# A change to a kernel

A Trainium2 kernel in Tile. Each change is traced through the code before it is run; then its result is given, and at the end why.

## The inputs

From the reference program:

~~~python
D_MODEL = 1024
BATCH = 1
SEQ = 512
DEPTH = 1
PLE_DIM = 256
NORM_EPS = 1e-6
DA_HEADS = 4
DA_HEAD_DIM = 64
DA_V_DIM = 2 * DA_HEAD_DIM
DA_QK = DA_HEADS * 2 * DA_HEAD_DIM
DA_WIDTH = DA_HEADS * DA_V_DIM
DA_IN_WIDTH = 2 * DA_QK + DA_WIDTH
ROPE_THETA = 500000.0
ROT_DIM = DA_HEAD_DIM // 4
Q_BLOCK = 128
RW_HEAD = 64
RW_WIDTH = D_MODEL - DA_WIDTH
RW_HEADS = RW_WIDTH // RW_HEAD
DECAY_LORA = 64
AAA_LORA = 64
GATE_LORA = 128
RW_IN_WIDTH = 3 * RW_WIDTH + DECAY_LORA + AAA_LORA + GATE_LORA
RW_GN_EPS = 64e-5
IN_WIDTH = DA_IN_WIDTH + RW_IN_WIDTH
PEER_HEADS = 8
N_KEYS = 128
N_EXPERTS = N_KEYS * N_KEYS
PEER_TOPK = 16
PEER_QDIM = 256
PEER_HALF = PEER_QDIM // 2
TOKEN_BLOCK = 128
kernel_name = "hymba_diffattn_rwkv7_peer_block"
~~~

The reference program's inputs, by name, type and shape:

~~~text
x: float32 [1, 512, 1024]
p: float32 [1, 1, 512, 256]
positions: int32 [1, 512]
norm_mix_g: float32 [1, 1024]
w_in: float32 [1, 1024, 3328]
lam_q1: float32 [1, 64]
lam_k1: float32 [1, 64]
lam_q2: float32 [1, 64]
lam_k2: float32 [1, 64]
da_subln_g: float32 [1, 128]
rw_mu: float32 [1, 1792]
rw_w0: float32 [1, 512]
rw_w_up: float32 [1, 64, 512]
rw_a0: float32 [1, 512]
rw_a_up: float32 [1, 64, 512]
rw_g_up: float32 [1, 128, 512]
rw_k_k: float32 [1, 512]
rw_k_a: float32 [1, 512]
rw_r_k: float32 [1, 8, 64]
rw_ln_g: float32 [1, 512]
rw_ln_b: float32 [1, 512]
w_out: float32 [1, 1024, 1024]
norm_ffn_g: float32 [1, 1024]
peer_w_q: float32 [1, 1024, 2048]
peer_sub_keys: float32 [1, 8, 2, 128, 128]
peer_u: float32 [1, 16384, 1024]
peer_v: float32 [1, 16384, 1024]
norm_ple_g: float32 [1, 1024]
ple_gate_w: float32 [1, 1024, 1024]
ple_proj_w: float32 [1, 256, 1024]
norm_final_g: float32 [1024]
~~~

## The kernel

This version passes the check below. Parts that the changes do not touch are left out, as marked.

~~~python
import math
from contextlib import ExitStack
import numpy as np
import concourse.bass as bass
import concourse.tile as tile
from concourse import mybir
F32 = mybir.dt.float32
F32R = mybir.dt.float32r
F16 = mybir.dt.float16
I32 = mybir.dt.int32
U32 = mybir.dt.uint32
AF = mybir.ActivationFunctionType
OP = mybir.AluOpType
AX = mybir.AxisListType
PSUM = bass.MemoryType.PSUM
T = 512
D = 1024
NB = 4
# ... lines 19 to 37 left out
def bcast_row(ap, n):
    return bass.AP(tensor=ap.tensor, offset=ap.offset, ap=[[0, 128], [1, n]])
def by_row(ap):
    return bass.AP(tensor=ap.tensor, offset=ap.offset, ap=[[512, 4], [2048, 32], [1, 512]])
class Kernel:
# ... lines 43 to 46 left out
    def debug(self, name, src, dst=None):
        if name in self.dbg:
            self.nc.sync.dma_start(self.a[name] if dst is None else dst, src)
# ... lines 50 to 58 left out
    def pool(self, ctx, name, bufs=1, **kw):
        if kw.get("space") != bass.MemoryType.DRAM:
            kw["reuse_waits"] = "tile"
        return ctx.enter_context(self.tc.tile_pool(name=name, bufs=bufs, **kw))
# ... lines 63 to 66 left out
    def rsqrt(self, pool, x, cols, name):
        nc = self.nc
        half = pool.tile([128, cols], F32, name=name + "h")
        nc.vector.tensor_scalar(half, x, -0.5, None, op0=OP.mult)
# ... lines 71 to 73 left out
        nc.vector.tensor_scalar(guess, bits, -1.0, float(0x5F3759DF), op0=OP.mult, op1=OP.add)
        y, t = guess.bitcast(F32), bits.bitcast(F32)
        for _ in range(3):
            nc.vector.tensor_tensor(t, y, half, op=OP.mult)
            nc.vector.tensor_tensor(t, t, y, op=OP.mult)
            nc.vector.scalar_tensor_tensor(y, t, 1.5, y, op0=OP.add, op1=OP.mult)
        return y
    def rstd(self, pool, ss, n, eps, cols=1, name="rs"):
        r = pool.tile([128, cols], F32, name=name + "m")
        self.nc.vector.tensor_scalar(r, ss, 1.0 / n, eps, op0=OP.mult, op1=OP.add)
        return self.rsqrt(pool, r, cols, name)
    def behind(self, i, first):
        self.tc.add_manual_dep(i.ins, first.ins.name, mybir.DependencyInfo(
            mybir.DependencyClass.NoSync, mybir.DependencyReason.DATA), reason="order")
    def squares(self, scr, h, ss):
        self.behind(self.nc.scalar.activation(scr, h, AF.Square, accum_out=ss), self.last_hi)
# ... lines 90 to 93 left out
    def split_later(self, hi, lo, src, eng=None, g=None):
        nc = self.nc
        eng = eng or nc.vector
        if g is not None and eng is nc.gpsimd:
            eng.tensor_scalar(src, src, g, None, op0=OP.mult)
            g = None
        self.last_hi = nc.scalar.activation(hi, src, AF.Copy, **({} if g is None else {"scale": g}))
        def rest():
            if g is None:
# ... lines 103 to 108 left out
    def transpose_split(self, psum, xn, hi, lo, t0=0, k_to=0, tag="tp"):
        nc = self.nc
        nk = xn.shape[1] // 128
        for k0 in range(0, nk, 4):
# ... lines 113 to 116 left out
            d = slice(k_to + k0, k_to + k0 + kn)
            self.split(hi[:, d, t0:t0 + 128], lo[:, d, t0:t0 + 128], ps[:, :kn, :])
    def fetch(self, src, pattern=None):
        raw = self.wp.tile([128, D], F32, name="wraw", tag="raw", bufs=3)
        n = 1
        for x in src.shape[1:]:
            n *= x
        self.nc.sync.dma_start(raw[:, :n] if len(src.shape) == 2 else
                               raw[:, :n].rearrange("p (k n) -> p k n", k=src.shape[1]), src)
        return raw[:, :n]
    def halves_of(self, n):
        whi = self.wp.tile([128, D], F32R, name="whi", tag="hi", bufs=2)
        wlo = self.wp.tile([128, D], F32R, name="wlo", tag="lo", bufs=2)
        return whi[:, :n], wlo[:, :n]
    def halves(self, raw, eng=None):
        whi, wlo = self.halves_of(raw.shape[1])
        self.split(whi, wlo, raw, eng)
        return whi, wlo
    def stream(self, w, c0, n, nk=KC, eng=None, g=None):
        for k in range(0, nk, 2):
            raw = self.fetch(w[k * 128:(k + 2) * 128, c0:c0 + n].rearrange("(k p) n -> p k n", k=2))
            if g is None:
                hi, lo = self.halves(raw, eng)
            else:
                hi, lo = self.halves_of(raw.shape[1])
            for j in range(2):
                s = slice(j * n, (j + 1) * n)
                if g is not None:
                    self.split(hi[:, s], lo[:, s], raw[:, s], eng, g[:, k + j:k + j + 1])
                yield k + j, hi[:, s], lo[:, s]
# ... lines 147 to 149 left out
    def proj_steps(self, psum, hi, lo, w, c0, n, consume, nk=KC, eng=None, g=None, among={}):
        nc = self.nc
        accs = [psum.tile([128, 512], F32, name=f"acc{b}", tag="acc", bufs=4) for b in range(NB)]
        for k, whi, wlo in self.stream(w, c0, n, nk, eng, g):
            for step in among.get(k, ()):
                step()
            for b in range(NB):
                s = slice(b * 128, b * 128 + 128)
# ... lines 158 to 161 left out
            if k < nk - 1:
                yield
        for b in range(NB):
            consume(b, accs[b][:, :n])
        yield
    def resident(self, pool, w, ks, eng=None, g=None):
        out = []
        for k in ks:
            raw = self.fetch(w[k * 128:(k + 1) * 128, :])
            if k < 2:
                hi, lo = self.halves_of(raw.shape[1])
# ... lines 173 to 175 left out
            self.split(hi, lo, raw, eng[k % len(eng)] if eng else None, None if g is None else g[:, k:k + 1])
            out.append((hi, lo))
        return out
    def proj_block(self, psum, hi, lo, w, consume, bufs=4):
        for e in range(2):
            self.proj_parts(psum, [(hi, lo, e)], w, [lambda ps: consume(e, ps)], bufs)
    def proj_parts(self, psum, parts, w, consumers, bufs=4):
        nc = self.nc
        outs = [psum.tile([128, 512], F32, name="accr", tag="acc", bufs=bufs) for _ in parts]
        for k, (whi, wlo) in enumerate(w):
            for o, (hi, lo, e) in zip(outs, parts):
                d = slice(512 * e, 512 * e + 512)
                hk, lk = (x[k // 4][:, k % 4] if isinstance(x, list) else x[:, k] for x in (hi, lo))
                nc.tensor.matmul(o, hk, whi[:, d], start=(k == 0), stop=False)
                nc.tensor.matmul(o, hk, wlo[:, d], start=False, stop=False)
                nc.tensor.matmul(o, lk, whi[:, d], start=False, stop=(k == len(w) - 1))
        for o, consume in zip(outs, consumers):
            consume(o)
    def mixer_consts(self, pool):
        nc, a = self.nc, self.a
        def same_chunk(t, keep_le=None):
            v = t.rearrange("p (c r) -> p c r", c=4)
            nc.gpsimd.affine_select(v, v, pattern=[[-32, 4], [0, 32]], base=0, channel_multiplier=1,
                                    compare_op=OP.is_ge, fill=0.0)
            nc.gpsimd.affine_select(v, v, pattern=[[32, 4], [0, 32]], base=31, channel_multiplier=-1,
                                    compare_op=OP.is_ge, fill=0.0)
            if keep_le == 0:
                nc.gpsimd.affine_select(t, t, pattern=[[1, 128]], base=0, channel_multiplier=-1,
                                        compare_op=OP.is_ge, fill=0.0)
            elif keep_le == 1:
                nc.gpsimd.affine_select(t, t, pattern=[[1, 128]], base=0, channel_multiplier=-1,
                                        compare_op=OP.is_gt, fill=0.0)
            elif keep_le == 2:
                nc.gpsimd.affine_select(t, t, pattern=[[-1, 128]], base=0, channel_multiplier=1,
                                        compare_op=OP.is_gt, fill=0.0)
        self.tri_le = pool.tile([128, 128], F32, name="tri_le")
        nc.gpsimd.memset(self.tri_le, -EXPH)
        same_chunk(self.tri_le, 0)
# ... lines 214 to 223 stand in the diff
                                compare_op=OP.is_ge, fill=0.0)
        nc.gpsimd.affine_select(self.chunk_ind, self.chunk_ind, pattern=[[32, 4]], base=31, channel_multiplier=-1,
                                compare_op=OP.is_ge, fill=0.0)
        causal = pool.tile([128, 128], F32, name="causal")
        nc.gpsimd.memset(causal, 0.0)
        nc.gpsimd.affine_select(causal, causal, pattern=[[-1, 128]], base=0, channel_multiplier=1,
                                compare_op=OP.is_ge, fill=MASK)
        self.causal = pool.tile([128, 128], F32R, name="causal_r")
        nc.gpsimd.tensor_copy(self.causal, causal)
        self.ident_r = pool.tile([128, 128], F32R, name="ident_r")
        nc.gpsimd.tensor_copy(self.ident_r, self.ident)
        self.w_up = pool.tile([65, 512], F32, name="w_up")
        nc.sync.dma_start(self.w_up[0:64, :], a["rw_w_up"])
        nc.sync.dma_start(self.w_up[64:65, :], a["rw_w0"])
        self.a_up = pool.tile([65, 512], F32, name="a_up")
        nc.sync.dma_start(self.a_up[0:64, :], a["rw_a_up"])
        nc.sync.dma_start(self.a_up[64:65, :], a["rw_a0"])
        self.k_k = self.load_bcast(pool, "rw_k_k", 512)
        self.k_a = self.load_bcast(pool, "rw_k_a", 512)
        self.r_k = self.load_bcast(pool, "rw_r_k", 512)
    def late_consts(self, pool):
        nc, a = self.nc, self.a
        self.g_up = pool.tile([128, 512], F32, name="g_up")
# ... lines 247 to 251 left out
    def lambdas(self, pool):
# ... lines 253 to 261 left out
        self.behind(nc.scalar.activation(e, e, AF.Exp), self.last_z)
        self.nlam = pool.tile([128, 1], F32, name="nlam")
        nc.vector.tensor_sub(self.nlam, e[:, 1:2], e[:, 0:1])
        nc.vector.tensor_scalar(self.nlam, self.nlam, -LAM_INIT, None, op0=OP.add)
    def rope_tables(self, pool, tmp):
# ... lines 267 to 277 left out
        nc.vector.tensor_tensor(ang, pf[:, :, None].to_broadcast([128, NB, 8]),
                                freq[:, None, :].to_broadcast([128, NB, 8]), op=OP.mult)
# ... lines 280 to 293 left out
        def reduce(y, name):
            q = f(name + "q")
            nc.vector.tensor_scalar(q, y, 1.0 / (2 * math.pi), MAGIC, op0=OP.mult, op1=OP.add)
            nc.vector.tensor_scalar(q, q, MAGIC, None, op0=OP.subtract)
            for c in P:
                nc.vector.scalar_tensor_tensor(y, q, -c, y, op0=OP.mult, op1=OP.add)
        def high(y, step, name):
            h = f(name)
            m = MAGIC * step
            nc.vector.tensor_scalar(h, y, m, None, op0=OP.add)
# ... lines 304 to 308 left out
        terms = []
        for step, nme in ((2.0 ** 20, "h2"), (2.0 ** 9, "h1")):
            h = high(x0, step, nme)
            c = parts(math.remainder(step, 2 * math.pi), 12)
            y = f(nme + "y")
            nc.vector.tensor_scalar(y, h, c[0] / step, None, op0=OP.mult)
            reduce(y, nme)
            for cc in c[1:]:
                nc.vector.scalar_tensor_tensor(y, h, cc / step, y, op0=OP.mult, op1=OP.add)
            terms.append(y)
        reduce(x0, "x0")
        for y in terms:
            nc.vector.tensor_add(x0, x0, y)
        reduce(x0, "xr")
        self.sin = pool.tile([128, NB, 8], F32, name="sin")
        self.cos = pool.tile([128, NB, 8], F32, name="cos")
        lim = 3.1415925
        nc.vector.tensor_scalar(x0, x0, lim, -lim, op0=OP.min, op1=OP.max)
        self.behind(nc.scalar.activation(self.sin.rearrange("p b j -> p (b j)"), x0, AF.Sin), self.last_z)
        w = f("xw")
        nc.vector.tensor_scalar(x0, x0, math.pi / 2, None, op0=OP.add)
        nc.vector.tensor_scalar(w, x0, math.pi, -2 * math.pi, op0=OP.is_gt, op1=OP.mult)
        nc.vector.tensor_add(x0, x0, w)
# ... lines 332 to 340 stand in the diff
        zt = {}
        mu = self.p2("mu")
        nc.sync.dma_start(mu[:, :n], bcast_row(self.a["rw_mu"][:, g0:g0 + n], n))
        def consume(b, ps):
            zt[b] = self.p2("z")
            self.last_z = nc.scalar.activation(zt[b][:, :n], ps, AF.Copy, scale=rs[:, b:b + 1])
            if b == NB - 1:
                for x in range(NB):
                    shift(x)
        def shift(b):
            z, zp = zt[b], self.p2("zp")
            nc.sync.dma_start(zp[1:113, :n], z[0:112, :n])
            nc.sync.dma_start(zp[113:128, :n], z[112:127, :n])
            if b == 0:
                nc.vector.memset(zp[0:1, :n], 0.0)
            else:
                nc.sync.dma_start(zp[0:1, :n], zt[b - 1][127:128, :n])
            nc.gpsimd.tensor_tensor(zp[:, :n], zp[:, :n], z[:, :n], op=OP.subtract)
            nc.gpsimd.tensor_tensor(zp[:, :n], zp[:, :n], mu[:, :n], op=OP.mult)
            o = alloc()
            nc.gpsimd.tensor_tensor(o, z[:, :n], zp[:, :n], op=OP.add)
            zs[b] = o
        return zs, consume
    def rw_keys(self, k):
        nc, sm, p2 = self.nc, self.small, self.p2
        kk = p2("kk")
        self.behind(nc.vector.tensor_mul(kk, k, self.k_k), self.last_lo)
        sq = p2("ksq")
        self.behind(nc.scalar.activation(sq, kk, AF.Square), self.last_hi)
        nr = sm.tile([128, 8], F32, name="knr")
        nc.vector.tensor_reduce(nr, sq.rearrange("p (h i) -> p h i", h=8), axis=AX.X, op=OP.add)
# ... lines 372 to 374 left out
        nc.vector.tensor_tensor(kk3, kk3, nr[:, :, None].to_broadcast([128, 8, 64]), op=OP.mult)
        return kk
    def rw_prepare(self, b, psum, r, k, v, kk, lx, st):
        nc = self.nc
        ident, sm, p2, p4 = self.ident, self.small, self.p2, self.p4
        st["v"] = v
        nc.sync.dma_start(by_row(self.d_v[b]), v)
        self.behind(nc.scalar.activation(lx[:, 0:64], lx[:, 0:64], AF.Tanh), self.mark)
        self.behind(nc.scalar.activation(lx[:, 128:256], lx[:, 128:256], AF.Sigmoid), self.mark)
# ... lines 384 to 390 left out
        st["lg"] = sm.tile([128, 128], F32, name="lg", bufs=NB)
        nc.vector.tensor_copy(st["lg"], pt[:, 2, :])
        p1 = psum.tile([128, 512], F32, name="plw", tag="mm")
        nc.tensor.matmul(p1, lw[:, 0, :], self.w_up, start=True, stop=True)
        sw = p2("sw")
        nc.scalar.activation(sw, p1, AF.Sigmoid)
        pa = psum.tile([128, 512], F32, name="pla", tag="mm")
        nc.tensor.matmul(pa, lw[:, 1, :], self.a_up, start=True, stop=True)
        aa = p2("aa")
        nc.scalar.activation(aa, pa, AF.Sigmoid)
        pc = psum.tile([128, 512], F32, name="pcum", tag="mm")
        nc.tensor.matmul(pc, self.tri_le, sw, start=True, stop=True)
        e_in, e_inv, e_ex, e_end = p2("e_in"), p2("e_inv"), p2("e_ex"), p2("e_end")
        self.anchor = nc.vector.scalar_tensor_tensor(e_ex, sw, EXPH, pc, op0=OP.mult, op1=OP.add)
# ... lines 405 to 407 left out
        pr = psum.tile([128, 512], F32, name="prem", tag="mm")
        nc.tensor.matmul(pr, self.tri_gt, sw, start=True, stop=True)
        nc.scalar.activation(e_end, pr, AF.Exp)
# ... lines 411 to 413 left out
        st["pc"] = sm.tile([128, 4, 4], F32, name="pcc", bufs=NB)
        nc.scalar.activation(st["pc"], pp, AF.Exp)
        yield
        ka = p2("ka")
        nc.vector.scalar_tensor_tensor(ka, aa, 1.0, self.k_a, op0=OP.subtract, op1=OP.mult)
        k2 = k
        nc.vector.scalar_tensor_tensor(k2, ka, 1.0, k, op0=OP.add, op1=OP.mult)
        al, rt = e_ex, e_in
        nc.vector.scalar_tensor_tensor(al, kk, -1.0, e_ex, op0=OP.mult, op1=OP.mult)
        nc.sync.dma_start(self.d_xg[b][:, 0:512], al)
        nc.vector.tensor_mul(rt, r, e_in)
        self.anchor = nc.vector.tensor_mul(aa, aa, kk)
        yield
        be, kt = p2("be"), p2("kt")
        nc.vector.tensor_mul(be, aa, e_inv)
        nc.vector.tensor_mul(kt, k2, e_inv)
        bon = e_inv
        nc.vector.tensor_mul(bon, r, k2)
        nc.vector.tensor_mul(bon, bon, self.r_k)
        st["bonus"] = sm.tile([128, 8], F32, name="bonus", bufs=NB)
        bh, kh = aa, k2
        nc.vector.tensor_mul(bh, aa, e_end)
        self.anchor = nc.vector.tensor_mul(kh, k2, e_end)
        nc.sync.dma_start(by_row(self.d_bh[b]), bh)
        nc.sync.dma_start(by_row(self.d_kh[b]), kh)
        yield
        nc.vector.tensor_reduce(st["bonus"], bon.rearrange("p (h i) -> p h i", h=8), axis=AX.X, op=OP.add)
        art = p4("art", [128, 4, 2, 128])
        bet, ktt = p2("beT"), p2("ktT")
        st["rtT"] = p2("rtT", [128, 4, 128])
        for src, dst in ((be, bet), (al, art[:, :, 0, :]), (rt, art[:, :, 1, :]), (kt, ktt)):
            pt = psum.tile([128, 4, 128], F32, name="ptr", tag="tp")
            for m in range(4):
                nc.tensor.transpose(pt[:, m, :], src[:, m * 128:(m + 1) * 128], ident)
            if dst is bet or dst is ktt:
                nc.scalar.activation(dst, pt.rearrange("p m t -> p (m t)"), AF.Copy)
            else:
                nc.scalar.activation(dst, pt, AF.Copy)
# ... lines 452 to 491 stand in the diff
        x, pr = (self.p2(y, [128, 16, 32]) for y in ("sol_x", "sol_p"))
        uf, xf = (y.rearrange("p s t -> p (s t)") for y in (u, x))
        nc.gpsimd.memset(x, 0.0)
        for par in range(2):
            q = slice(64 * par, 64 * par + 64)
            nc.sync.dma_start(uf[q], self.ad[half])
            nc.gpsimd.memset(xf[q, par:512:34], 1.0)
# ... lines 499 to 505 stand in the diff
        td = self.td[half]
        for par in range(2):
            dst = bass.AP(tensor=td.tensor, offset=td.offset + 32 * par, ap=[[1024, 64], [64, 16], [1, 32]])
            nc.sync.dma_start(dst, x[64 * par:64 * par + 64])
    def rw_solved(self, b, st, post, psum):
        nc = self.nc
        tt = self.p4("tt", [128, 8, 128])
        nc.gpsimd.memset(tt, 0.0)
        for c in range(4):
            q = slice(32 * c, 32 * c + 32)
            td = self.td[b // 2]
            src = bass.AP(tensor=td.tensor, offset=td.offset + (b % 2 * 32 + c * 8) * 1024,
                          ap=[[32, 32], [1024, 8], [1, 32]])
            nc.sync.dma_start(tt[q, :, 32 * c:32 * c + 32], src)
        xg = self.p4("xg", [128, 2, 512])
        nc.sync.dma_start(xg.rearrange("p x c -> p (x c)"), self.d_xg[b])
        st["bh"], st["yk"] = self.p2("bhr"), self.p2("ykr")
        nc.sync.dma_start(st["bh"], by_row(self.d_bh[b]))
        nc.sync.dma_start(st["yk"], self.d_yk[b])
        st["bk"], st["uv"] = self.p4("bk", [128, 4, 4, 64]), self.p4("uv", [128, 4, 4, 64])
        for par in range(2):
            o = 64 * par
            for dst, x in ((st["bk"][o:o + 32], self.d_bh[b]), (st["bk"][o + 32:o + 64], self.d_kh[b]),
                           (st["uv"][o + 32:o + 64], self.d_v[b])):
                nc.sync.dma_start(dst.rearrange("p c m i -> p (c m) i"), bass.AP(tensor=x.tensor, offset=x.offset + o,
                                                                                 ap=[[2048, 32], [128, 16], [1, 64]]))
        wu = post.tile([128, 2, 8, 64], F32, name="wu", bufs=2)
        for q in range(2):
            ps = psum.tile([128, 4, 2, 64], F32, name="pwu", tag="mm")
            for h in range(4):
                d = slice((4 * q + h) * 64, (4 * q + h) * 64 + 64)
                nc.tensor.matmul(ps[:, h, :, :], tt[:, 4 * q + h, :], xg[:, :, d], start=True, stop=True)
            nc.scalar.activation(wu[:, :, 4 * q:4 * q + 4, :], ps.rearrange("p h x v -> p x h v"), AF.Copy)
        st["wu"] = wu
        for c in range(4):
            for par in range(2):
                nc.sync.dma_start(st["uv"][64 * par:64 * par + 32, c], wu[32 * c:32 * c + 32, 1, par::2, :])
# ... lines 543 to 560 stand in the diff
        st["s"] = []
        s = s_in
        for c in range(4):
            st["s"].append(s)
            if b == NB - 1 and c == 3:
                break
            ps = psum.tile([128, 4, 64], F32, name="pst", tag="tp")
            last = s is None
            for h in range(8):
                m, o = h // 2, 64 * (h % 2)
                nc.tensor.matmul(ps[o:o + 64, m, :], st["bk"][o:o + 64, c, m, :], st["uv"][o:o + 64, c, m, :],
                                 start=(m == 0), stop=last and m == 3, skip_group_check=True)
            new = self.p2("state", [128, 4, 64])
            if s is None:
                nc.vector.tensor_copy(new, ps)
            else:
                for h in range(8):
                    m, o = h // 2, 64 * (h % 2)
                    nc.tensor.matmul(ps[o:o + 64, m, :], st["mt"][o:o + 64, c, m, :], s[o:o + 64, m, :],
                                     start=False, stop=(m == 3), skip_group_check=True)
                nc.vector.tensor_tensor(new, s, st["pc"][:, :, c, None].to_broadcast([128, 4, 64]), op=OP.mult)
                nc.vector.tensor_tensor(new, ps, new, op=OP.add)
            s = new
            yield
        st["after"] = s
    def rw_out(self, b, st, psum, out):
        nc = self.nc
        sm = self.small
        p3 = psum.tile([128, 512], F32, name="plg", tag="mm")
        nc.tensor.matmul(p3, st["lg"], self.g_up, start=True, stop=True)
        g = self.p2("rwg")
        nc.scalar.activation(g, p3, AF.Copy)
        bv = self.p2("bv", [128, 8, 64])
        nc.gpsimd.tensor_tensor(bv, st["v"].rearrange("p (h v) -> p h v", h=8),
                                st["bonus"][:, :, None].to_broadcast([128, 8, 64]), op=OP.mult)
        bvf = bv.rearrange("p h v -> p (h v)")
        nc.gpsimd.tensor_tensor(bvf, bvf, self.ln_b, op=OP.add)
        y = self.p2("y", [128, 8, 64])
# ... lines 599 to 611 stand in the diff
                o, q = slice(64 * par, 64 * par + 64), slice(32 * c, 32 * c + 32)
                nc.tensor.matmul(py[par][q, m, :], st["rp"][o, m, q], s[o, m, :], start=False,
                                 stop=(m == 3), skip_group_check=True)
        for par in range(2):
            nc.vector.tensor_tensor(y[:, par:8:2, :], py[par], yk[:, par:8:2, :], op=OP.add)
        mean = sm.tile([128, 8], F32, name="mean")
        nc.vector.tensor_reduce(mean, y, axis=AX.X, op=OP.add)
        nc.vector.tensor_scalar(mean, mean, 1.0 / 64, None, op0=OP.mult)
        nc.vector.tensor_tensor(y, y, mean[:, :, None].to_broadcast([128, 8, 64]), op=OP.subtract)
        sq = self.p2("ysq", [128, 8, 64])
        nc.scalar.activation(sq, y, AF.Square)
        var = sm.tile([128, 8], F32, name="var")
        nc.vector.tensor_reduce(var, sq, axis=AX.X, op=OP.add)
        r = self.rstd(sm, var, 64, 64e-5, cols=8, name="grs")
        nc.vector.tensor_tensor(y, y, r[:, :, None].to_broadcast([128, 8, 64]), op=OP.mult)
        yf = y.rearrange("p h v -> p (h v)")
        nc.vector.tensor_mul(yf, yf, self.ln_g)
        nc.vector.tensor_add(yf, yf, bvf)
        nc.vector.tensor_mul(out, yf, g)
    def da_prepare(self, b, z, zT, psum):
        nc = self.nc
        v = z.rearrange("p (g d) -> p g d", g=8)
        t1, t2 = v[:, :, 0:8], v[:, :, 8:16]
        cos = self.cos[:, b, None, :].to_broadcast([128, 8, 8])
        sin = self.sin[:, b, None, :].to_broadcast([128, 8, 8])
# ... lines 637 to 642 left out
        nc.vector.tensor_tensor(t2, m[:, 2], m[:, 3], op=OP.add)
# ... lines 644 to 647 left out
        if isinstance(hi, list):
            for i in range(2):
                d = slice(b * 128, b * 128 + 128)
# ... lines 651 to 653 left out
    def da_block(self, b, qT, kT, vs, psum, out):
# ... lines 655 to 658 left out
        st = sm.tile([128, 4, 4], F32, name="sm")
        for h in range(4):
            pq = self.p4("pexp", [128, 2, 512])
            p = [pq[:, 0], pq[:, 1]]
            ps = [psum.tile([128, 512], F32, name="psS", tag="acc", bufs=4) for c in range(2)]
            for i, j in ((0, 0), (0, 1), (1, 0)):
                for c in range(2):
                    o = slice(64 * c, 64 * c + 64)
                    nc.tensor.matmul(ps[c][:, :nk], qT[i][o, h, :], kT[j][h // 2][o, h % 2, :nk],
                                     start=i + j == 0, stop=i == 1)
            for c in range(2):
                nc.tensor.matmul(ps[c][:, b * 128:nk], self.ident_r, self.causal, start=False, stop=True,
                                 skip_group_check=True)
# ... lines 672 to 679 left out
            self.anchor = nc.vector.scalar_tensor_tensor(p[0][:, :nk], p[1][:, :nk], f, p[0][:, :nk], op0=OP.mult, op1=OP.add)
# ... lines 681 to 683 left out
            if h % 2 == 0:
                ah2 = self.p4("ah", [128, 2, 4, 128])
            ah = ah2[:, h % 2]
            nc.scalar.activation(ah[:, :b + 1, :], pt[:, :b + 1, :], AF.Copy)
            av.append(ah)
            yield
        po = psum.tile([128, 4, 128], F32, name="po", tag="acc", bufs=4)
# ... lines 691 to 697 left out
        sq = self.p2("osq", [128, 4, 128])
        nc.scalar.activation(sq, po, AF.Square)
        nc.vector.tensor_reduce(ss, sq, axis=AX.X, op=OP.add)
# ... lines 701 to 707 left out
    def ple_proj(self, psum):
        a = self.a
        w = [self.halves(self.fetch(a["ple_proj_w"][k * 128:(k + 1) * 128, :]), self.nc.gpsimd) for k in range(2)]
        hi, lo = (self.p4(f"p{x}", [128, 2, T], F32R) for x in ("hi", "lo"))
        raw = self.fetch(a["pT"].rearrange("(k p) t -> p k t", k=2))
        self.split(*(x.rearrange("p k t -> p (k t)") for x in (hi, lo)), raw, self.nc.gpsimd)
        yield
        for b in range(NB):
            s = slice(b * 128, b * 128 + 128)
            for e in range(2):
                def eat(ps):
                    o = self.p2("pp")
                    self.nc.scalar.activation(o, ps, AF.Copy)
                    self.nc.sync.dma_start(self.pd[b][:, 512 * e:512 * e + 512], o)
                self.proj_parts(psum, [(hi[:, :, s], lo[:, :, s], e)], w, [eat])
                yield
    def mixers(self, ocat_pool, psum):
        tc, nc, a = self.tc, self.nc, self.a
        w = a["w_in"]
        with ExitStack() as ctx:
            dram = self.pool(ctx, "mx_dram", space=bass.MemoryType.DRAM)
            self.ad = [dram.tile([64, 1024], F32, name=f"ad{i}") for i in range(2)]
            self.td = [dram.tile([64, 1024], F32, name=f"td{i}") for i in range(2)]
            self.d_xg = [dram.tile([128, 1024], F32, name=f"d_xg{b}") for b in range(NB)]
            self.d_bh, self.d_kh, self.d_v, self.d_yk = ([dram.tile([128, 512], F32, name=f"d_{x}{b}") for b in range(NB)]
                                               for x in ("bh", "kh", "v", "yk"))
# ... lines 734 to 742 left out
            self.pages = self.pool(ctx, "mx_pages")
            ssx = cpool.tile([128, NB], F32, name="ss_mix")
            def columns(k):
                xt = self.p4("xt", [128, 2, T])
                nc.sync.dma_start(xt, a["xT"][k * 128:(k + 2) * 128, :].rearrange("(k p) t -> p k t", k=2))
                self.split(hi[:, k:k + 2], lo[:, k:k + 2], xt)
            def square(b):
                x = self.p4("xb")
# ... lines 751 to 754 left out
            p2, p4 = self.p2, self.p4
# ... lines 756 to 760 left out
            for tag, c0, n in (("k", 512, 512), ("l", 1536, 256), ("r", 0, 512), ("v", 1024, 512)):
                z, consume = self.shift_group(rs, (lambda: self.small.tile([128, 256], F32, name="zsl", bufs=NB))
                                              if tag == "l" else (lambda: p2("zs")), c0, n)
# ... lines 764 to 769 left out
            zd, qT, kT, vs = {}, {}, [[p4(f"kT{x}{i}", [128, 2, T], F32R) for i in range(2)]
                                  for x in ("hi", "lo")], {}
            def eat_z(b, ps):
                zd[b] = p2("z")
                nc.scalar.activation(zd[b], ps, AF.Copy, scale=rs[:, b:b + 1])
            def eat_v(b, ps):
                vs[b] = p2("dav")
                nc.scalar.activation(vs[b], ps, AF.Copy, scale=rs[:, b:b + 1])
            sts = [{} for b in range(NB)]
            solve = self.rw_solve(0)
            def projections():
                for i, eat in enumerate((eat_z, eat_z, eat_v)):
                    yield from self.proj_steps(psum, hi, lo, w, 512 * i, 512, eat, g=g)
                    for b in range(NB) if i < 2 else ():
                        if i == 0:
                            qT[b] = [p2(f"qT{x}", [128, 4, 128], F32R) for x in ("hi", "lo")]
                        self.da_prepare(b, zd[b], kT if i else qT[b], psum)
                        if b % DAP == DAP - 1:
                            yield
# ... lines 789 to 805 left out
            def rw():
                s = None
                for b in range(NB):
                    self.rw_solved(b, sts[b], post, psum)
                    yield
                    yield from self.rw_states(b, sts[b], s, psum)
                    s = sts[b]["after"]
                    self.rw_out(b, sts[b], psum, ocat[b][:, 512:1024])
                    yield
            def da():
                for b in range(NB):
                    yield from self.da_block(b, qT[b], kT, vs, psum, ocat[b][:, 0:512])
# ... lines 818 to 837 left out
    def out_proj(self, ocat, first, h, ss, psum):
        nc, a = self.nc, self.a
        with ExitStack() as ctx:
# ... lines 841 to 845 left out
            for b in range(NB):
                T_of[b] = first if b == 0 else [act.tile([128, KC, 128], F32R, name=f"o{x}{b}") for x in ("hi", "lo")]
                self.transpose_split(psum, ocat[b][:, 0:512], *T_of[b], tag="mm")
                self.transpose_split(psum, ocat[b][:, 512:1024], *T_of[b], k_to=4, tag="mm")
                if b == 1:
                    w += self.resident(act, a["w_out"], range(2, KC), (nc.vector, nc.gpsimd))
                def eat(b, e, ps):
                    d = slice(512 * e, 512 * e + 512)
                    nc.vector.tensor_tensor(h[b][:, d], ps, h[b][:, d], op=OP.add)
                    scr = act.tile([128, 512], F32, name="sqo", bufs=2)
# ... lines 856 to 861 left out
    def top16(self, tmp, src, n, vals, idx):
# ... lines 863 to 865 left out
        rest = tmp.tile([128, n], F32, name=f"rest{n}", bufs=2)
# ... lines 867 to 869 left out
    def retrieve(self, hi, lo, pool):
# ... lines 871 to 874 left out
        runs, n = [], 0
# ... lines 876 to 878 left out
        with ExitStack() as ctx:
# ... lines 880 to 882 left out
            keys = qp.tile([128, 16, 128], F32, name="keys", bufs=1)
            nc.sync.dma_start(keys, a["sub_keys"])
            num = qp.tile([128, n], F16, name="num", bufs=1)
            nc.gpsimd.iota(num, pattern=[[1, n]], base=0, channel_multiplier=0,
                           allow_small_or_imprecise_dtypes=True)
            with ExitStack() as c2:
                psum = self.pool(c2, "q_psum", 4, space=PSUM)
                for cg in range(4):
                    accs = [psum.tile([128, 512], F32, name=f"accq{j}", tag="acc") for j in range(4)]
                    for k, whi, wlo in self.stream(a["peer_w_q"], cg * 512, 512, eng=nc.gpsimd if cg else nc.vector):
                        for j in range(4):
                            q = slice(j * 128, j * 128 + 128)
# ... lines 895 to 898 left out
                    for j in range(4):
                        nc.scalar.activation(qT[:, j, :], accs[j], AF.Copy)
# ... lines 901 to 907 left out
            for b in (1, 2, 3, 0):
# ... lines 909 to 911 left out
                nc.vector.tensor_tensor(g, g, mx[:, :, None].to_broadcast([128, 8, 16]), op=OP.subtract)
                nc.scalar.activation(g, g, AF.Exp)
                sm = tmp.tile([128, 8], F32, name="gsm")
                nc.vector.tensor_reduce(sm, g, axis=AX.X, op=OP.add)
                nc.vector.reciprocal(sm, sm)
                nc.vector.tensor_tensor(g, g, sm[:, :, None].to_broadcast([128, 8, 16]), op=OP.mult)
        return ids, best
    def pick(self, b, cg, ps, tmp, num, n, runs, ids, best):
# ... lines 920 to 928 left out
        row = tmp.tile([128, 2, 16], F32, name="srow")
        nc.scalar.activation(row, sf[:, :, 0, :], AF.Copy, scale=float(NKEY))
        cand = tmp.tile([128, 2, n], F32, name="cand")
        cid = tmp.tile([128, 2, n], F32, name="cid")
        for i, ni, nj, at in runs:
            shape = [128, 2, ni, nj]
            nc.vector.tensor_tensor(cand[:, :, at:at + ni * nj].rearrange("p h (i j) -> p h i j", j=nj),
                                    sv[:, :, 0, i:i + ni, None].to_broadcast(shape),
                                    sv[:, :, 1, None, 0:nj].to_broadcast(shape), op=OP.add)
# ... lines 938 to 949 left out
        nc.vector.tensor_copy(p16, pos[:, :, :, None].to_broadcast([128, 2, 16, 2]))
        oh = tmp.tile([128, 2, 16, n], F16, name="oh1")
        for j in range(2):
            nc.vector.tensor_tensor(oh[:, j].rearrange("p k (c d) -> p k c d", d=2),
                                    num.rearrange("p (c d) -> p c d", d=2)[:, None].to_broadcast([128, 16, n // 2, 2]),
                                    p16[:, j, :, None, :].to_broadcast([128, 16, n // 2, 2]), op=OP.is_equal)
        for j in range(2):
            sel = tmp.tile([128, 16, n], F32, name="sel")
            nc.gpsimd.tensor_tensor(sel, oh[:, j], cid[:, j, None, :].to_broadcast([128, 16, n]), op=OP.mult)
            self.sels.append((ids[b][:, 2 * cg + j, :], sel))
    def sum_up(self):
        for x, sel in self.sels:
            self.nc.vector.tensor_reduce(x, sel, axis=AX.X, op=OP.add)
        self.sels = []
    def peer(self, outer, acc0, hdram, rp, hi, lo, xn0, u2, close):
# ... lines 965 to 974 left out
        with ExitStack() as ctx:
            dram = self.pool(ctx, "pe_dram", space=bass.MemoryType.DRAM)
# ... lines 977 to 979 left out
            ahead = [dram.tile([128, NT], F32, name=f"ahead{n}") for n in range(AHEAD)]
# ... lines 981 to 985 left out
            def halves(tick, eng=nc.vector):
                kind, c = tick
                raw = weights[tick]
                weights[tick] = self.halves_of(raw.shape[1])
# ... lines 990 to 992 left out
            def hidden(c, psum, among=()):
                whi, wlo = weights.pop(("H", c))
                ps = psum.tile([128, NT], F32, name="phid", tag="hid")
                for k in range(KC):
                    s = slice(k * 128, k * 128 + 128)
# ... lines 998 to 1002 left out
                if c < AHEAD:
                    g = rp.tile([128, D], F32, name="row", bufs=ROWS)[:, :NT]
                else:
                    g = cp.tile([128, NT], F32, name="gelu", bufs=3)
# ... lines 1007 to 1011 left out
            def recall(c):
                if c < AHEAD:
                    cs[c] = cp.tile([128, NT], F32, name="gelu", bufs=3)
# ... lines 1015 to 1051 left out
            for b in range(1, NB):
                s = slice((b - 1) * 128, b * 128)
# ... lines 1054 to 1056 left out
                it = rp.tile([128, D], F32, name="row", bufs=ROWS)[:, :NT].bitcast(I32)
# ... lines 1058 to 1061 left out
                nc.vector.tensor_copy(ij[:, :, s, :], it[:, 1:3, :, None].to_broadcast([128, 2, 128, 2]))
                g2 = pt[:, 1, :, None].to_broadcast([128, 128, 2])
# ... lines 1064 to 1067 left out
            def gate_hot(grp, q):
# ... lines 1069 to 1071 left out
                s = slice(q * TB, q * TB + TB)
                def spread(v, n):
                    return v[:, s, None, :].to_broadcast([128, TB, n // 2, 2])
                def pairs(x):
                    return x.rearrange("p t (n d) -> p t n d", d=2)
                def count(c0, n):
                    return iot[:, c0:c0 + n].rearrange("p (n d) -> p n d", d=2)[:, None].to_broadcast([128, TB, n // 2, 2])
# ... lines 1079 to 1084 left out
            def gate_dense(grp, at, jj, gi, psum):
                ps = psum.tile([128, TB, GRP], F32, name="pg", tag="g")
# ... lines 1087 to 1090 left out
                nc.scalar.activation(o, ps.rearrange("p t i -> p i t"), AF.Copy)
# ... lines 1092 to 1105 left out
            def combine(c, psum, among=()):
                vhi, vlo = weights.pop(("V", c))
                chi, clo = cs.pop(c)
                for b in range(NB - 1):
                    s = slice(b * 128, b * 128 + 128)
# ... lines 1111 to 1113 left out
                    for lhs, rhs in ((chi, vhi), (chi, vlo), (clo, vhi)):
                        for e in range(2):
                            nc.tensor.matmul(outs[b, e], lhs[:, s], rhs[:, 512 * e:512 * e + 512],
                                             start=(c == 0 and rhs is vhi and lhs is chi),
                                             stop=(c == NKEY - 1 and lhs is clo))
# ... lines 1119 to 1128 left out
            def issue(upto):
                while state["issued"] < min(upto, len(queue)):
# ... lines 1131 to 1134 left out
                    row = rp.tile([128, D], F32, name="row", bufs=ROWS)
                    nc.gpsimd.indirect_dma_start(out=row, out_offset=None, in_=a["peer_u" if kind == "U" else "peer_v"],
                                                 in_offset=bass.IndirectOffsetOnAxis(ap=idx[:, k:k + 1], axis=0))
                    rows[kind, k] = row
            def use():
# ... lines 1140 to 1148 left out
                elif kind == "V":
                    row = rows.pop((kind, k))
                    nc.vector.scalar_tensor_tensor(acc0, row, hid0[:, k:k + 1], acc0, op0=OP.mult, op1=OP.add)
                else:
                    s = slice(k * 16, k * 16 + 16)
# ... lines 1154 to 1164 left out
            with tc.manual_schedule():
# ... lines 1166 to 1175 left out
                for i in range(AHEAD, len(ticks)):
                    kind, n = ticks[i]
                    fetch((ticks + [("T", k) for k in range(3)])[i + 3])
                    if i + 3 >= len(ticks):
                        r = rp.tile([128, D], F32, name="row", bufs=ROWS)
# ... lines 1181 to 1212 left out
        return ph, [acc0] + res, outs, [list(x) for x in zip(*first_T)], g_ple, [weights["T", k] for k in range(3)]
    def tail(self, psum, h, outs, first, g, begun):
        tc, nc, a = self.tc, self.nc, self.a
        with ExitStack() as ctx:
# ... lines 1217 to 1239 left out
            def add(b):
                for e in range(2):
                    d = slice(512 * e, 512 * e + 512)
                    nc.vector.tensor_tensor(h[b][:, d], outs[b - 1, e], h[b][:, d], op=OP.add)
            def squares(b):
                ssb = tmp.tile([128, 1], F32, name="ss")
                nc.scalar.activation(tmp.tile([128, D], F32, name="sqs", bufs=1), h[b], AF.Square, accum_out=ssb)
                self.rms(rs[:, b:b + 1], ssb)
            def part(b, c0, n, ks, order):
                for k in ks:
                    if k == order[0]:
                        accs[b, c0] = psum.tile([128, 512], F32, name="accr", tag=next(banks))[:, :n]
                    o, d = accs[b, c0], slice(c0, c0 + n)
                    hk, lk = (x[k // 4][:, k % 4] if isinstance(x, list) else x[:, k] for x in hs[b])
# ... lines 1254 to 1256 left out
            def eat(b, c0, n, i):
                d = slice(c0, c0 + n)
                sg = tmp.tile([128, 512], F32, name="psg")[:, :n]
                last = nc.scalar.activation(sg, accs.pop((b, c0)), AF.Sigmoid, scale=rs[:, b:b + 1])
                if (b, c0 + n) == (NB - 1, D):
                    self.behind(nc.scalar.activation(tmp.tile([128, 1], F32, name="early"), self.eps, AF.Sqrt), last)
# ... lines 1263 to 1265 left out
            def finish(b, n):
                r = tmp.tile([128, 1], F32, name="ssr")
                nc.vector.tensor_reduce(r, ss[b][:, :n], axis=AX.X, op=OP.add)
# ... lines 1269 to 1272 left out
                for e in range(2):
                    d = slice(512 * e, 512 * e + 512)
# ... lines 1275 to 1281 left out
            add(1)
            weight(1)
            add(2)
            weight(2)
            weight(3)
            for b in range(1, NB):
# ... lines 1288 to 1291 left out
                if b == 1:
                    add(3)
# ... lines 1294 to 1311 left out
    def build(self):
        nc, a = self.nc, self.a
        with ExitStack() as ctx:
            base = self.pool(ctx, "base")
            self.setup(base, self.pool(ctx, "weights"))
            dram = self.pool(ctx, "dram", space=bass.MemoryType.DRAM)
            self.pd = [dram.tile([128, D], F32, name=f"pd{b}") for b in range(NB)]
# ... lines 1319 to 1321 left out
                def tile(s, *args, **kw):
                    s.pool = s.pool or self.pool(octx, "ocat", side="right")
                    return s.pool.tile(*args, **kw)
# ... lines 1325 to 1336 left out
            g = self.load_bcast(inp, "norm_ffn_g", D, bufs=1)
# ... lines 1338 to 1340 left out
            hd = [dram.tile([128, D], F32, name=f"hd{b}") for b in range(1, NB)]
            with ExitStack() as c2:
# ... lines 1343 to 1350 left out
                with ExitStack() as c3:
                    psum = self.pool(c3, "n2_ps", 2, space=PSUM)
                    for b in range(NB):
# ... lines 1354 to 1357 left out
                        for d in (slice(0, 512), slice(512, D)):
# ... lines 1359 to 1365 left out
                for src, dst in ((hi, dhi), (lo, dlo)):
                    nc.sync.dma_start(dst.bitcast(F32), src[:, :, 128:].bitcast(F32))
# ... lines 1368 to 1401 left out
def kernel(**inputs):
# ... lines 1403 to 1407 left out
    for n, v in laid.items():
        arrays[f"in_{n}_dram"] = v
        aps[n] = nc.dram_tensor(f"in_{n}_dram", v.shape, mybir.dt.from_np(v.dtype), kind="ExternalInput").ap()
# ... lines 1411 to 1415 left out
~~~

## The check

Each version is built for the chip and then run in the instruction-level simulator with its race detector on. The run must end, and the outputs must be finite and agree with the reference within bounds. A version can fail by a data race, a semaphore race, a deadlock, NaN or inf, wrong values, a read of memory that it has not written, or a refusal by the build. The simulator fills memory that was never written with NaN and refuses most reads of bytes that still belong to an earlier tile. Tile gives a tile its slot at its first write; tiles of one tag take their slots in the order in which the code first writes them, while other ready work may be reordered; a deadlock over slots is found when the kernel is built.

## Change 1, to the kernel above

~~~diff
--- before.py
+++ after.py
@@ -214,10 +214,14 @@
         self.tri_gt = pool.tile([128, 128], F32, name="tri_gt")
         nc.gpsimd.memset(self.tri_gt, -EXPH)
         same_chunk(self.tri_gt, 2)
-        self.mask2 = pool.tile([128, 2, 128], F32, name="mask2")
-        nc.gpsimd.memset(self.mask2, 1.0)
-        same_chunk(self.mask2[:, 0, :], 1)
-        same_chunk(self.mask2[:, 1, :], 0)
+        full = self.p2("mask", [128, 2, 128])
+        nc.gpsimd.memset(full, 1.0)
+        same_chunk(full[:, 0, :], 1)
+        same_chunk(full[:, 1, :], 0)
+        self.mask2 = pool.tile([128, 2, 32], F32, name="mask2")
+        for c in range(4):
+            q = slice(32 * c, 32 * c + 32)
+            nc.gpsimd.tensor_copy(self.mask2[q], full[q, :, q])
         self.chunk_ind = pool.tile([128, 4], F32, name="chunk_ind")
         nc.gpsimd.memset(self.chunk_ind, -EXPH)
         nc.gpsimd.affine_select(self.chunk_ind, self.chunk_ind, pattern=[[-32, 4]], base=0, channel_multiplier=1,
@@ -332,9 +336,9 @@
         nc.vector.tensor_scalar(x0, x0, lim, -lim, op0=OP.min, op1=OP.max)
         nc.scalar.activation(self.cos.rearrange("p b j -> p (b j)"), x0, AF.Sin)
     def p2(self, name, shape=(128, 512), dt=F32):
-        return self.pages.tile(list(shape), dt, name=name, tag="p2", bufs=26)
+        return self.pages.tile(list(shape), dt, name=name, tag="p2", bufs=32)
     def p4(self, name, shape=(128, 1024), dt=F32):
-        return self.pages.tile(list(shape), dt, name=name, tag="p4", bufs=15)
+        return self.pages.tile(list(shape), dt, name=name, tag="p4", bufs=12)
     def shift_group(self, rs, alloc, g0, n):
         nc = self.nc
         zs = {}
@@ -452,40 +456,40 @@
                 if src is rt:
                     self.anchor = nc.vector.tensor_copy(st["rtT"], pt)
         yield
-        aab, aak, ark = (p4(x, [128, 8, 128]) for x in ("aab", "aak", "ark"))
-        st["arb"] = p4("arb", [128, 8, 128])
-        for lhs, d0, d1 in ((bet, aab, st["arb"]), (ktt, aak, ark)):
-            for m2 in range(2):
-                ps = [psum.tile([128, 2, 2, 128], F32, name="psA", tag="mm") for s in range(2)]
-                for mm in range(2):
-                    m = 2 * m2 + mm
-                    for s in range(2):
-                        q = slice(64 * s, 64 * s + 64)
-                        nc.tensor.matmul(ps[s][:, mm, :, :], lhs[q, m * 128:(m + 1) * 128], art[q, m, :, :],
-                                         start=True, stop=True)
-                for s in range(2):
-                    h = slice(4 * m2 + s, 4 * m2 + s + 3, 2)
-                    nc.vector.tensor_tensor(d0[:, h, :], ps[s][:, :, 0, :],
-                                            self.mask2[:, None, 0, :].to_broadcast([128, 2, 128]), op=OP.mult)
-                    self.anchor = nc.vector.tensor_tensor(
-                        d1[:, h, :], ps[s][:, :, 1, :], self.mask2[:, None, 1, :].to_broadcast([128, 2, 128]),
-                        op=OP.mult)
-            yield
-            if lhs is bet:
+        st["ab"] = self.diagonal(psum, bet, art, "ab")
+        yield
+        for c in range(4):
+            ad = self.ad[b // 2]
+            dst = bass.AP(tensor=ad.tensor, offset=ad.offset + (b % 2 * 32 + c * 8) * 1024,
+                          ap=[[32, 32], [1024, 8], [1, 32]])
+            nc.sync.dma_start(dst, st["ab"][32 * c:32 * c + 32, :, 0, :])
+        ak = self.diagonal(psum, ktt, art, "ak")
+        yield
+        for x, dram in ((0, self.d_xg[b][:, 512:1024]), (1, self.d_yk[b])):
+            pg = psum.tile([128, 8, 64], F32, name="pg", tag="mm")
+            for h in range(8):
                 for c in range(4):
                     q = slice(32 * c, 32 * c + 32)
-                    ad = self.ad[b // 2]
-                    dst = bass.AP(tensor=ad.tensor, offset=ad.offset + (b % 2 * 32 + c * 8) * 1024,
-                                  ap=[[32, 32], [1024, 8], [1, 32]])
-                    nc.sync.dma_start(dst, aab[q, :, 32 * c:32 * c + 32])
-        for x, dram in ((aak, self.d_xg[b][:, 512:1024]), (ark, self.d_yk[b])):
-            pg = psum.tile([128, 8, 64], F32, name="pg", tag="mm")
-            for h in range(8):
-                nc.tensor.matmul(pg[:, h, :], x[:, h, :], v[:, h * 64:h * 64 + 64], start=True, stop=True)
+                    nc.tensor.matmul(pg[q, h, :], ak[q, h, x, :], v[q, h * 64:h * 64 + 64], start=True, stop=True)
             g = p2("akv")
             nc.scalar.activation(g, pg.rearrange("p h v -> p (h v)"), AF.Copy)
             nc.sync.dma_start(dram, g)
             yield
+    def corners(self):
+        return [(i % 2, (i // 2 + 2 * (i % 2)) % 4) for i in range(8)]
+    def diagonal(self, psum, lhs, art, name):
+        nc = self.nc
+        ps = [psum.tile([128, 4, 2, 32], F32, name="psA", tag="mm") for s in range(2)]
+        for m in range(4):
+            for s, c in self.corners():
+                q, d = slice(64 * s, 64 * s + 64), slice(32 * c, 32 * c + 32)
+                nc.tensor.matmul(ps[s][d, m, :, :], lhs[q, m * 128 + 32 * c:m * 128 + 32 * c + 32], art[q, m, :, d],
+                                 start=True, stop=True)
+        a = self.p2(name, [128, 8, 2, 32])
+        for s in range(2):
+            self.anchor = nc.vector.tensor_tensor(
+                a[:, s:8:2, :, :], ps[s], self.mask2[:, None, :, :].to_broadcast([128, 4, 2, 32]), op=OP.mult)
+        return a
     def rw_solve(self, half):
         nc = self.nc
         u = self.p4("sol_u", [128, 32, 32])
@@ -499,7 +503,7 @@
         nc.gpsimd.memset(uf[:, 0:1024:33], 1.0)
         for t in range(1, 32):
             n, m = (t + 1) // 2, t + 1
-            (self.behind if half == 1 and t == 1 else (lambda i, j: i))(nc.vector.tensor_tensor(pr[:, :n, :m], x[:, :n, :m],
+            (self.behind if half == 2 else (lambda i, j: i))(nc.vector.tensor_tensor(pr[:, :n, :m], x[:, :n, :m],
                                                 u[:, None, :m, t].to_broadcast([128, n, m]), op=OP.mult), self.anchor)
             nc.vector.tensor_reduce(x[:, :n, t], pr[:, :n, :m], axis=AX.X, op=OP.add)
             yield
@@ -543,18 +547,17 @@
         mt = self.p4("mt", [128, 4, 4, 64])
         for c in range(4):
             q = slice(32 * c, 32 * c + 32)
-            pm = psum.tile([128, 4, 64], F32, name="pmt", tag="mm")
+            pm = psum.tile([128, 4, 96], F32, name="pmt", tag="mm")
             for h in range(8):
-                m, o = h // 2, 64 * (h % 2)
-                nc.tensor.matmul(pm[o:o + 64, m, :], wu[q, 0, h, :], st["bh"][q, h * 64:h * 64 + 64],
+                m, o = h // 2, slice(64 * (h % 2), 64 * (h % 2) + 64)
+                nc.tensor.matmul(pm[o, m, 0:64], wu[q, 0, h, :], st["bh"][q, h * 64:h * 64 + 64],
                                  start=True, stop=True)
-            nc.scalar.activation(mt[:, c, :, :], pm, AF.Copy)
+            for h in range(8):
+                m, o = h // 2, slice(64 * (h % 2), 64 * (h % 2) + 64)
+                nc.tensor.matmul(pm[o, m, 64:96], wu[q, 0, h, :], st["ab"][q, h, 1, :], start=True, stop=True)
+            nc.scalar.activation(mt[:, c, :, :], pm[:, :, 0:64], AF.Copy)
+            nc.vector.tensor_tensor(st["rtT"][:, :, q], pm[:, :, 64:96], st["rtT"][:, :, q], op=OP.add)
         st["mt"] = mt
-        pr = psum.tile([128, 4, 128], F32, name="prp", tag="mm")
-        for h in range(8):
-            m, o = h // 2, 64 * (h % 2)
-            nc.tensor.matmul(pr[o:o + 64, m, :], wu[:, 0, h, :], st["arb"][:, h, :], start=True, stop=True)
-        nc.vector.tensor_tensor(st["rtT"], pr, st["rtT"], op=OP.add)
         st["rp"] = st["rtT"]
     def rw_states(self, b, st, s_in, psum):
         nc = self.nc
@@ -599,13 +602,12 @@
         yk = st["yk"].rearrange("p (h v) -> p h v", h=8)
         py = [psum.tile([128, 4, 64], F32, name="py", tag="mm") for par in range(2)]
         for m in range(4):
-            for par in range(2):
-                nc.tensor.matmul(py[par][:, m, :], st["arb"][:, 2 * m + par, :], st["wu"][:, 1, 2 * m + par, :],
-                                 start=(m == 0), stop=False, skip_group_check=True)
+            for par, c in self.corners():
+                q = slice(32 * c, 32 * c + 32)
+                nc.tensor.matmul(py[par][q, m, :], st["ab"][q, 2 * m + par, 1, :], st["wu"][q, 1, 2 * m + par, :],
+                                 start=(m == 0), stop=st["s"][c] is None and m == 3, skip_group_check=True)
         for m in range(4):
-            for i in range(8):
-                par = i % 2
-                c = (i // 2 + 2 * par) % 4
+            for par, c in self.corners():
                 s = st["s"][c]
                 if s is None:
                     continue
~~~

### Trace

**1. The hunks.**
- a. `mask2` shrinks from [128,2,128] to [128,2,32]. It is copied on GpSimd from a new `p2` tile `full`.
- b. Tag `p2` goes from 26 to 32 slots, tag `p4` from 15 to 12.
- c. Four `p4` tiles (`aab`, `aak`, `ark`, `arb`) give way to two `p2` tiles, `ab` and `ak`, made by the new `diagonal`. The `ad` DMA reads `ab`. The `pg` matmuls become 32-row pieces. `psA` and `pg` keep tag "mm".
- d. The manual edge of `rw_solve` now needs `half == 2`.
- e. `pmt` grows to [128,4,96] and takes the `rtT` update. `prp` is removed.
- f. The first `py` matmuls become 32-row pieces in `corners()` order, with a new `stop`.

**2. Mask (a).** Does `self.pages` exist when `mixer_consts` calls `p2`? The call of `mixer_consts` is left out. `full` is 2×128×4 = 1024 B, inside a 2 KiB slot. `memset(full, 1.0)` writes all of it. The copy `mask2[q] ← full[q, :, q]` has shape [32,2,32] on both sides, and c = 0..3 covers partitions 0–127. Each copy reads the partitions that it writes. Entry (p, x, j) is the old mask at column 32c+j, the diagonal block.

**3. Space and slots (b).** Before: 26×2048 + 15×4096 = 114,688 B. After: 32×2048 + 12×4096 = 114,688 B, and `mask2` frees 768 B, so SBUF does not grow.

Can 12 `p4` slots deadlock? `arb` lived from `rw_prepare` to `rw_out` of its block, up to four at once, and `aab`, `aak`, `ark` added three short-lived tiles. All leave the tag, against three slots lost. In `p2`, up to four `ab` plus one `ak` arrive against six slots gained, and `full` dies after the copies. `ab` is 8×2×32×4 = 2048 B, exactly the slot. A slot count is not the whole matter, since first writes follow code order, and the interleaving in lines 789–805 and 818–837 is left out. The printed lines show no cycle.

**4. `corners()`.** For i = 0..7 it yields (0,0), (1,2), (0,1), (1,3), (0,2), (1,0), (0,3), (1,1). All eight pairs appear once, by the formula of the loop it replaces in `rw_out`.

**5. `diagonal` (c).** `ps[s]` is 4×2×32×4 = 1024 B, padded to one bank, and the two tiles are live together in separate banks. For m=0, s=1, c=2, the stationary operand `lhs[64:128, 64:96]` has K=64, M=32. The moving operand `art[64:128, 0, :, 64:96]` has 64 columns, and the output is `ps[1][64:96, 0]`. For m=3, s=0, c=3, `lhs[0:64, 480:512]` ends at the tile's edge and the output starts at partition 96.

Do two row tiles share a bank? The rows follow s, and so does the bank: `ps[0]` sees rows 0–63 only, `ps[1]` rows 64–127 only. Every matmul has `start=True, stop=True`, so cleared bits harm no sum. All 4×4 blocks of each tile are written before the VectorE read. `a[:, s:8:2]` holds head 2m+s, equal to the old 4·m2+s+2·mm. That read takes one PSUM input and one SBUF input, which is legal, and the two values of s fill `a`.

**6. The `ad` DMA (c).** The source `ab[32c:32c+32, :, 0, :]` is [32,8,32], the same values as `aab[q, :, 32c:32c+32]`. The destination pattern is unchanged. For b=1, c=3 the offset is (32+24)×1024, and the last element is 57,344 + 992 + 7,168 + 31 = 65,535, inside `ad`.

**7. The `pg` matmuls (c).** `pg` is [128,8,64] fp32, 2048 B, one bank. The old matmul had K=128 and used the whole array. The new line is `matmul(pg[q, h, :], ak[q, h, x, :], v[q, ...])` inside `for c in range(4)`. For h=0 the operands start at partitions 0, 32, 64 and 96 in turn, and so do the outputs. The row tile follows the operands' start partition, so four consecutive matmuls come from four row tiles, all into the bank of `pg`.

The values are right, because the old operand was zero off the diagonal blocks. Are the writes ordered? No other engine's instruction lies between them, and Tile gives two TensorE instructions queue order only. The Trainium skill, page "TensorE: Matmul & The Clock Gate", states that matmuls start and end in program order but that those on distinct row groups run concurrently, a few nanoseconds apart. So these four overlap in time.

The Trainium skill, page "PSUM — Partial Sum Buffer", quotes the vendor: different row tiles cannot access one bank at the same time, and software must separate them. Its measurement shows the error for row tiles in one bank × quadrant. Here the four outputs lie in four quadrants, a case which that measurement does not cover. The vendor's rule has no quadrant exception for row tiles, and Tile's own exception likewise names the bank. Against this, `rw_states` already sends rows 0–63 and 64–127 to different quadrants of one `ps`, which shows some tolerance but involves another tile size. The suspicion stays open: a bank conflict at c=0 against c=1.

**8. The dropped edge (d).** `td` and `ad` have two entries, so `half` is 0 or 1 and `behind` is never called. The edge was of class `NoSync`, an ordering hint on VectorE. The data dependencies on `x`, `u` and `pr` remain with Tile. `self.anchor` is still evaluated, as before.

**9. `pmt` (e).** The tile is 4×96×4 = 1536 B, one bank. All sixteen matmuls of one `pm` use rows `q`, so one row tile. For h=7 the outputs are `pm[64:128, 3, 0:64]` and `[64:96]` in columns. The operand `ab[q, h, 1, :]` starts at the same partition as `wu[q]`. The old `pr` column block c drew only on rows of chunk c, so the update of `rtT[:, :, q]` is equal. ScalarE and VectorE both read the bank, and Tile serialises two engines on one bank of a tensor. The removed `prp` took along only its own slot wait and the read of `arb`.

**10. `py` (f).** For m=0 each of the eight pieces carries `start`. The piece (par, c) clears bits only in quadrant c of `py[par]`, so no other quadrant's sum is lost. For m=1..3 the bits are clear and the write overwrites. The second loop then adds. For b=0, c=0 the state is `None`, and the new `stop` ends that group at m=3.

The rows now follow c while the bank follows par. `py[0]` receives rows 0, 32, 64, 96 with one matmul to `py[1]` between each, about as close in time as in step 7. In the passing code each `py[par]` saw either the full array or rows `o` of its own par. This is the same conflict, met later.

**11. Weighing.** Shapes, coverage, accumulation bits and space close. The slot question depends on lines left out. The one new hazard on printed lines is unordered writes from different row tiles into one bank, first in `pg`, then in `py`. It arises on every schedule if the conflict is judged by bank, and vanishes if it is judged by bank × quadrant. The measured collisions are all within one quadrant, every piece here writes only quadrant c through `pg[q, h, :]` and `py[par][q, m, :]`, and `rw_states` agrees with that reading. The riskiest access is the `pg` matmul, and the index `q` on its output is what keeps the writes apart. The forecast is a pass, with a data race as the main alternative.

Verdict before the run: it passes the check (chance of passing: 62 in 100).

### Result

The version passed the check.

## Why change 1 passed

A near version failed with a data race:

~~~text
PsumBankConflict: PSUM bank conflict (core 0): PE WRITE(psA_1162) and the earlier PE WRITE(psA_1162) both use PSUM bank 6, partitions 64-95, and nothing orders them: the earlier instruction is PE instruction #509 and engine PE is only synchronized with PE instructions through #503. PSUM collision: two Tensor Engine matmuls from different row tiles (stationary operands at SBUF partitions 64 and 0, tiling mode 64x32) write the same PSUM bank quadrant (partitions 64-95 and 64-95) without ordering. The PE array runs different row tiles of one tiling mode concurrently; on trn2 this is NRT error 1004 (PSUM_COLLISION) at 4 or more fp32 columns per matmul and silently wrong sums at 1-2 columns.
[cut]
~~~

From that version to this one (the hunks that bear on the fault; one other is left out):

~~~diff
--- before.py
+++ after.py
@@ -480,13 +480,14 @@
     def diagonal(self, psum, lhs, art, name):
         nc = self.nc
-        ps = psum.tile([128, 8, 2, 32], F32, name="psA", tag="mm")
+        ps = [psum.tile([128, 4, 2, 32], F32, name="psA", tag="mm") for s in range(2)]
         for m in range(4):
             for s, c in self.corners():
                 q, d = slice(64 * s, 64 * s + 64), slice(32 * c, 32 * c + 32)
-                nc.tensor.matmul(ps[d, 2 * m + s, :, :], lhs[q, m * 128 + 32 * c:m * 128 + 32 * c + 32], art[q, m, :, d],
+                nc.tensor.matmul(ps[s][d, m, :, :], lhs[q, m * 128 + 32 * c:m * 128 + 32 * c + 32], art[q, m, :, d],
                                  start=True, stop=True)
         a = self.p2(name, [128, 8, 2, 32])
-        self.anchor = nc.vector.tensor_tensor(a, ps, self.mask2[:, None, :, :].to_broadcast([128, 8, 2, 32]),
-                                              op=OP.mult)
+        for s in range(2):
+            self.anchor = nc.vector.tensor_tensor(
+                a[:, s:8:2, :, :], ps[s], self.mask2[:, None, :, :].to_broadcast([128, 4, 2, 32]), op=OP.mult)
         return a
     def rw_solve(self, half):
~~~

The weakest place is `diagonal`. Its stationary operand starts at partition 0 or 64 by `s`, while the output quadrant follows `c`, so every quadrant is written from both row tiles.

In the near version one tile, `[128, 8, 2, 32]` (2048 B, one bank), took both through `ps[d, 2 * m + s, :, :]`. The message names this: `psA_1162`, bank 6, partitions 64-95, stationary operands at 64 and 0. The pair is likely `corners()` entries (1,2) and (0,2).

The rule comes from the message: row tiles of one tiling mode run concurrently, and unordered writes into one bank quadrant collide. The Trainium skill, page "PSUM — Partial Sum Buffer", measures the same error. Each matmul writes 64 columns, above the threshold of 4.

The line `ps = [psum.tile([128, 4, 2, 32], ...) for s in range(2)]` with `ps[s][d, m, :, :]` gives each row tile its own bank, as the two `psA` tiles did before the change.

In `pg[q, h, :]` and the first `py[par][q, m, :]` loop, four row tiles share a bank, but quadrant c gets rows c only. Here the sources differ: the message judges by quadrant, while the vendor rule quoted on that page forbids different row tiles to access the shared bank at the same time, with no quadrant exception. That case on a chip: not run.

The trace in hindsight. Step 5 closed the real risk ("The rows follow s, and so does the bank"), and step 11 decided the outcome by reading the conflict per quadrant.

The doubts of steps 7 and 10 are settled for the checker only: `pg` and `py` raised no conflict, and the near version's message names a bank quadrant. The pass also shows no slot deadlock at 32 and 12.

Step 10 missed several pairs, of which this is one: `py[0][64:96]` is written from rows 64-95 in the first loop and rows 0-63 in the second. The tiling modes differ, which likely explains the silence. Step 11's claim that the hazard "vanishes if it is judged by bank × quadrant" overlooked these pairs, and for `py` it needs that further condition.

Steps 2 (`self.pages`) and 3 (the interleaving) rested on left-out lines.

To carry over. When a change cuts matmuls into pieces with fewer than 128 contraction rows, list for each PSUM tile and each output quadrant the start partitions of the operands that write it. Two row tiles of one tiling mode that reach the same bank quadrant need separate PSUM tiles or an explicit ordering.
